# A change to a kernel

A Trainium2 kernel in raw Bass. Each change is traced through the code before it is run; then its result is given, and at the end why.

## The inputs

From the reference program:

~~~python
D_MODEL = 1024
BATCH = 1
SEQ = 512
DEPTH = 2
HEAD_DIM = 64
D_MIX = D_MODEL
N_META = 16
BLOCK = 128
PAD = BLOCK - N_META
ROPE_THETA = 500000.0
ROPE_DIM = HEAD_DIM // 4
NEG = -1e30
DSA_HEADS = 4
IDX_HEADS = 4
IDX_DIM = 64
TOPK_MAX = 256
FOX_HEADS = 4
GLA_HEADS = 4
GLA_DK = 64
GLA_DV = 128
GLA_RANK = 16
GLA_TAU = 16.0
GLA_CHUNK = 64
D_FF = ((8 * D_MODEL + 3 * 256 - 1) // (3 * 256)) * 256
IN_SPLITS = (
    DSA_HEADS * HEAD_DIM, HEAD_DIM, HEAD_DIM,
    IDX_HEADS * IDX_DIM, IDX_HEADS, IDX_DIM,
    FOX_HEADS * HEAD_DIM, FOX_HEADS * HEAD_DIM, FOX_HEADS * HEAD_DIM, FOX_HEADS,
    GLA_HEADS * GLA_DK, GLA_HEADS * GLA_DK, GLA_HEADS * GLA_DV, GLA_HEADS * GLA_DV, GLA_RANK,
)
N_IN = sum(IN_SPLITS)
kernel_name = 'hybrid_dsa_fox_gla_block'
_drawn_inputs = setup_inputs
def setup_inputs(seed: int = 0) -> dict:
    key = jax.random.key(seed)
    ks = jax.random.split(key, 16)
    f32 = jnp.float32
    def normal(k, shape, scale):
        return jax.random.normal(k, shape, f32) * scale
    def gain(k, shape):
        return 1.0 + 0.02 * jax.random.normal(k, shape, f32)
    return {
        'x': normal(ks[0], (BATCH, SEQ, D_MODEL), 1.0),
        'meta_tokens': normal(ks[1], (N_META, D_MODEL), 1.0),
        'attn_norm': gain(ks[2], (DEPTH, D_MODEL)),
        'w_in': normal(ks[3], (DEPTH, D_MODEL, N_IN), D_MODEL ** -0.5),
        'dsa_q_norm': gain(ks[4], (DEPTH, HEAD_DIM)),
        'dsa_k_norm': gain(ks[5], (DEPTH, HEAD_DIM)),
        'fox_q_norm': gain(ks[6], (DEPTH, HEAD_DIM)),
        'fox_k_norm': gain(ks[7], (DEPTH, HEAD_DIM)),
        'fox_f_bias': 2.0 + normal(ks[8], (DEPTH, FOX_HEADS), 0.1),
        'gla_gate_w2': normal(ks[9], (DEPTH, GLA_RANK, GLA_HEADS * GLA_DK), GLA_RANK ** -0.5),
        'gla_gate_b': normal(ks[10], (DEPTH, GLA_HEADS * GLA_DK), 0.1),
        'gla_out_norm': gain(ks[11], (DEPTH, GLA_DV)),
        'w_out': normal(ks[12], (DEPTH, D_MIX, D_MODEL), D_MIX ** -0.5),
        'ffn_norm': gain(ks[13], (DEPTH, D_MODEL)),
        'w_gate_up': normal(ks[14], (DEPTH, D_MODEL, 2 * D_FF), D_MODEL ** -0.5),
        'w_down': normal(ks[15], (DEPTH, D_FF, D_MODEL), D_FF ** -0.5),
    }
def setup_inputs(seed=0):
    import zlib
    import numpy as np
    out = dict(_drawn_inputs(seed))
    spreads = {}
    factors = {'dsa_q_norm': 8.0,
     'dsa_k_norm': 8.0,
     'fox_q_norm': 8.0,
     'fox_k_norm': 8.0,
     'gla_out_norm': 4.125}
    for name, (base, spread) in spreads.items():
        noise = np.random.default_rng([zlib.crc32(name.encode()), seed]).standard_normal(out[name].shape)
        drawn = base * np.exp(spread * noise) if base else spread * noise
        out[name] = jnp.asarray(drawn.astype(out[name].dtype))
    for name, factor in factors.items():
        out[name] = (out[name] * factor).astype(out[name].dtype)
    return out
~~~

## The kernel

This version passes the check below. Parts that the changes do not touch are left out, as marked.

~~~python
from contextlib import ExitStack
import numpy as np
import concourse.bass as bass
from concourse import mybir
F32 = mybir.dt.float32
F32R = mybir.dt.float32r
BF16 = mybir.dt.bfloat16
I32 = mybir.dt.int32
ALU = mybir.AluOpType
ACT = mybir.ActivationFunctionType
AX = mybir.AxisListType
DEPTH, D, SEQ, META = 2, 1024, 512, 16
NB = 5
BLK = -(-(META + SEQ) // NB)
N = -(-NB * BLK // 4) * 4
HALF = N // 2
NT = META + SEQ
CUT = NT // 2
QB = 128
NQ = 1 + SEQ // QB
KT = D // 128
# ... lines 22 to 28 left out
DKIK, IQ, SMALL, DQ, FQ, FK, FV, GQ, GK, GV, GG = 0, 1, 3, 4, 6, 8, 10, 12, 14, 16, 20
N_PROJ, N_OUT, N_GU, N_DN = 24, KT, 2, 3 * KT
UNITS = N_PROJ + N_OUT + N_GU + N_DN
# ... lines 32 to 44 left out
ACC_FFN = 2 + N_OUT + 1
EARLY_HID = 7
ROW_DV, ROW_LR, ROW_FF, ROW_IW = 0, 64, 96, 100
P_ATT, P_FFN, P_DQ, P_DK, P_FQ, P_FK, P_GO, P_GB, P_FB, P_W2 = 0, 8, 16, 17, 18, 19, 20, 21, 23, 24
P_NEXT = P_W2 + 256
N_PAR = P_NEXT + KT
C_ID, C_ONE, C_BLK, C_ROT, C_COS, C_SIN = 0, 128, 256, 384, 512, 512 + N
# ... lines 52 to 61 left out
PLACES = (IQ, IQ + 1, SMALL, FV, GV, GV + 1, GV + 2, GV + 3, DQ, DQ + 1, FQ, FQ + 1, GG, GG + 1, GG + 2, GG + 3,
# ... lines 63 to 70 left out
    return slice(0, QB if i else META)
PE, ACTE, DVEE, POOLE, DMAE = "PE", "ACT", "DVE", "POOL", "DMA"
ENGINES = (PE, ACTE, DVEE, POOLE, DMAE)
PIECES = 3
QUERY_UNITS = (DQ, DQ + 1, IQ, IQ + 1, FQ, FQ + 1, GQ, GQ + 1, GG, GG + 1, GG + 2, GG + 3)
def proj_halves(l):
# ... lines 77 to 82 stand in the diff
    return slice(hf * CUT, (hf + 1) * CUT)
ATTENDED = [[(g, i) for g, i in ATTEND_ORDER if i or l < DEPTH - 1] for l in range(DEPTH)]
HEADS = [[(g, i, h) for g, i in ATTENDED[l] for h in range(4)] for l in range(DEPTH)]
TURNED = [[(g, i, h) for g, i, h in HEADS[l] if i] for l in range(DEPTH)]
NORM_ORDER = [DKIK, DQ, DQ + 1, FQ, FQ + 1, FK, FK + 1] + [GV + h for h in range(4)]
SPLIT_SQUARES = (FQ, FQ + 1, FK, FK + 1, GV, GV + 1, GV + 2, GV + 3)
ROPED = ((DKIK, IQ, IQ + 1), (DQ, DQ + 1))
# ... lines 90 to 95 stand in the diff
MASKS = 12
CLEARED = {"clear_fox": 5, "clear_even": 8, "clear_gla_even": 9, "clear_gla_odd": 10}
def square_step(k):
    return ("square_parts" if k in SPLIT_SQUARES else "square", k)
def chains_of_steps(l):
    choose = []
# ... lines 102 to 104 left out
    return {
        "proj": [("proj", k, hf, p) for k, hf in proj_halves(l) for p in range(PIECES)],
        "prenorm": [("prenorm", 0)],
        "square": [square_step(k) for k in NORM_ORDER],
# ... lines 109 to 116 left out
        "turn_tile": [("turn_tile", k) for k in (SMALL, FV, FV + 1, GV, GV + 1, GV + 2, GV + 3)],
# ... lines 118 to 139 left out
PROJ_AT = [{s: n for n, s in enumerate(proj_halves(l))} for l in range(DEPTH)]
AUX_KINDS = ("prenorm", "norm", "rope", "turn_tile", "gate", "index", "logits", "turn", "meta_turn", "turn_k", "gla_att", "gla_out",
             "gla_kv", "back")
WIDE_KINDS = ("prenorm", "norm", "rope", "turn_tile", "gate", "turn_k", "gla_att", "gla_out")
# ... lines 144 to 146 left out
class Places:
    def __init__(self):
        self.last, self.begun = {}, [0] * RING
    def take(self, job, at):
        width = width_of(job)
        before = {}
        for b in range(at, at + width):
            if b in self.last:
                first, n = self.last[b]
                before[first] = max(n, before.get(first, 0))
        self.begun[at] += 1
        for b in range(at, at + width):
# ... lines 159 to 171 stand in the diff
     DMAE: "AEEAEAGAAEAEAGAAAAAAAAAAAAAAAAA"},
    {PE: "AAAAAABAAADAAAAAAAAAFLAAAAADAAMMAMADAMMAMAFMMAAADMMAAAAADAAAAADAAAAAAXXXAAAYYXAAMMaAMADMAAAAALLAAAXA"
        "PAAPAAAAZYZYXXAZYXAAAaAAAAAZYXbALAZYXZAAYXZYXZbYXAAMAaARRALMAPPALAAAAAALASTSARATRASTSdRATZYXTZYXZAYX"
        "ZYbXdADadZZAYYXADXZYZbXAYXZYXaZYXZDZYAYXdbXZYXZaZYYdXZbXYdZXYaZXYZXZYXYbDZYZYZaZdbfdffff",
     ACTE: "BACADAALPACIIHIDHMMAMCIDAMCMMAMMDMMCIIAJDCIIOADCJAXXXYYJXMaMMADMJALLAPXAPPYYXYXXAaAYPLYXYXYYKXXMaXAL"
          "MPPALALTUTATeTYUXYTAXYCYeXXDeaCYYUDYXXAYXCaYYXXDXYYUXYXaeYYeXXYeXAaXYYXCVXYYXDYVYVaVee",
     DVEE: "AAADAAAFPAIIHIADMHMMIADMNMAMFMMANDAIINANDNAIINAODAXXXNANXMMMMANNNNDANNNNNANNNANXNANNANNXXPXAPAPAPcXA"
# ... lines 179 to 189 left out
ON = {
    "prenorm": (PE, ACTE), "square": (ACTE,), "square_parts": (ACTE, POOLE), "norm": (PE, ACTE, DVEE),
    "gather": (DMAE,), "rope": (PE, DVEE), "spread": (DMAE,), "split_k": (ACTE, DVEE),
# ... lines 193 to 205 left out
    _, k, hf, p = step
# ... lines 207 to 229 left out
PARTS = [(slice(0, CUT), slice(CUT, NT))] * (DEPTH - 1) + [(slice(META, META + SEQ),)]
TOKEN_HALVES = [(slice(0, CUT), slice(CUT, NT))] * (DEPTH - 1) + [(slice(META, META + SEQ // 2), slice(META + SEQ // 2, META + SEQ))]
HALF_WIDTH = [CUT] * (DEPTH - 1) + [SEQ // 2]
class LayerSems:
    def __init__(self, sem, l):
# ... lines 235 to 279 left out
        self.acc_free = sem(f"acc_free_of{l}")
# ... lines 281 to 308 left out
def hybrid_block(nc, hT, weights, groups, params, consts, out):
    with ExitStack() as ctx:
        def sb(name, shape, dt=F32, scope=ctx):
            return scope.enter_context(nc.sbuf_tensor(name, shape, dt))
        def sem(name):
            return ctx.enter_context(nc.semaphore(name))
# ... lines 315 to 322 left out
        raw = sb("raw", [128, 2, KT, 128])
        whi = sb("whi", [128, 2, KT, 128], F32R)
        wlo = sb("wlo", [128, 2, KT, 128], F32R)
# ... lines 326 to 333 left out
        with ExitStack() as rounded_ones:
            sb("before_ones", [128, C_ONE], F32, rounded_ones)
            ones_r = sb("ones_r", [128, C_ROT - C_ONE], F32R, rounded_ones)
        cst = sb("cst", [128, N_CST])
        par_all = sb("par_all", [128, DEPTH, N_PAR])
# ... lines 339 to 342 left out
        sqb = sb("sqb", [128, 2, N])
        with ExitStack() as split_sums:
            sum_parts = sb("sum_parts", [128, 2, N], F32R, split_sums)
        rnb = sb("rnb", [128, 2, N])
        rstd = sb("rstd", [128, NT])
# ... lines 348 to 385 left out
        with ExitStack() as ffn:
# ... lines 387 to 389 left out
            with ExitStack() as form_sums:
                sb("before_forms", [128, 4, BLOCK], F32, form_sums)
                odd_x = sb("odd_x", [128, NT], F32, form_sums)
            with ExitStack() as form_sums:
                sb("before_sums", [128, 4, BLOCK], F32, form_sums)
                sb("beside_odd_x", [128, NT], F32, form_sums)
                form_sum = sb("form_sum", [128, 4, CUT], F32, form_sums)
            with ExitStack() as odd_groups:
# ... lines 398 to 403 left out
                s0 = sb("s0", [128, CUT], F32, odd_groups)
            hhi = sb("hhi", [128, MF, NT], F32R, ffn)
            fhi = sb("fhi", [128, PAIRS, 4, CUT], F32R, ffn)
            flo = sb("flo", [128, PAIRS, 4, CUT], F32R, ffn)
        ps = ctx.enter_context(nc.psum_tensor("ps", [128, 8 * 512], F32))
        gain_loaded = sem("gain_loaded")
        par_rest = sem("par_rest")
# ... lines 411 to 418 stand in the diff
        half_done = sem("half_done")
        xhi_ready = sem("xhi_ready")
        ones_rounded = sem("ones_rounded")
        x_ready = sem("x_ready")
        h_done = sem("h_done")
        stored = sem("stored")
        layer = [LayerSems(sem, l) for l in range(DEPTH)]
# ... lines 426 to 428 left out
        def bank(b, n, rows=slice(0, 128)):
            return ps[rows, b * 512:b * 512 + n]
# ... lines 431 to 436 left out
        def wide(l, b):
            return two_banks(b, CUT) if len(PARTS[l]) == 2 else bank(b, SEQ)
# ... lines 439 to 457 left out
        def place(k):
            return PLACES.index(k)
        def pair(k):
            return slice(place(k), place(k) + 2)
        def gla_q(hd):
            return place((GQ if hd % 2 else FK) + hd // 2)
        def split_q(n):
# ... lines 465 to 470 stand in the diff
            if n % 2:
                return raw4[:, 0], hi_a, sums_a, sums_lo_a, lo_raw_a
            return raw4[:, 1], hi_b, sums_b, sums_lo_b, lo_raw_b
        def group_banks(n):
            v = 4 * (n % 2)
# ... lines 476 to 481 left out
        def _(sp):
            def load_unit(n, b):
                sp.wait_ge(split_done, n + 1)
                sp.dma_start(raw[:, b].rearrange("p k n -> p (k n)"), weights[n]).then_inc(raw_loaded[b], 16)
            def load_h(k):
                sp.dma_start(h[:, k], hT[k * 128:(k + 1) * 128, :]).then_inc(h_loaded[k], 16)
            load_h(0)
            load_unit(0, 0)
            sp.dma_start(cst[:, 0:C_BLK], consts[:, 0:C_BLK]).then_inc(ones_loaded, 16)
# ... lines 491 to 494 left out
            sp.dma_start(par_all[:, 0, P_FFN:], params[0, :, P_FFN:]).then_inc(par_rest, 16)
            for l in range(1, DEPTH):
                sp.dma_start(par_all[:, l], params[l]).then_inc(par_rest, 16)
            for b in range(2):
                load_unit(2 + b, b)
            for l in range(DEPTH):
                ev, g0 = layer[l], l * GROUPS_7
                def proj(k, hf, p):
# ... lines 503 to 525 left out
                def load_group(n):
                    if n == 1:
                        sp.wait_ge(ev.acc_free, 2 + 1)
# ... lines 529 to 547 left out
            for k in range(KT):
                sp.wait_ge(layer[-1].acc_free, ACC_FFN + k + 1)
# ... lines 550 to 553 left out
            sp.wait_ge(layer[-1].acc_free, ACC_FFN + KT + 1)
# ... lines 555 to 557 left out
        def _(pool):
            pool.sem_inc(split_done, 2)
            def split_unit(n, b):
                pool.wait_ge(hi_done, n + 1)
                nc.gpsimd.tensor_tensor(wlo[:, b], raw[:, b], whi[:, b].bitcast(F32),
                                        ALU.subtract).then_inc(split_done, 1)
            for l in range(DEPTH):
                ev, g0 = layer[l], l * GROUPS_7
                split, zeroed = [2 + l * UNITS], [0]
                def proj(k, hf, p):
# ... lines 568 to 576 left out
                def masks():
                    if l:
                        pool.wait_ge(half_done, 4 + 2 * l * UNITS)
                    pool.wait_ge(cst_loaded, 16)
                    pool.wait_ge(split_done, 2 + split[0])
                    nc.gpsimd.memset(lr_parts[:].bitcast(F32), 0.0).then_inc(ev.masks_ready, 1)
                    nc.gpsimd.memset(causal16[:, 0:NT - QB], 0.0).then_inc(ev.masks_ready, 1)
                    pool.wait_ge(ev.masks_ready, 2)
                    nc.gpsimd.tensor_copy(causal16[:, NT - QB:], cols(C_CAU, QB)).then_inc(ev.masks_ready, 1)
# ... lines 586 to 599 left out
                def clear_fox():
                    pool.wait_ge(split_done, 2 + split[0])
# ... lines 602 to 606 left out
                def spread_sums():
                    pool.wait_ge(split_done, 2 + split[0])
# ... lines 609 to 614 left out
                def clear_even():
                    pool.wait_ge(split_done, 2 + split[0])
# ... lines 617 to 620 left out
                def clear_gla_even():
                    pool.wait_ge(split_done, 2 + split[0])
                    pool.wait_ge(ev.parted, 6)
                    cleared(nc.gpsimd.memset(feat[64:128, pair(FK)], 0.0))
                def clear_gla_odd():
                    pool.wait_ge(split_done, 2 + split[0])
                    pool.wait_ge(ev.even_q_ready, 1)
                    cleared(nc.gpsimd.memset(feat[0:64, pair(GQ)], 0.0))
                def square(k):
                    pool.wait_ge(ev.sq_whole, SPLIT_SQUARES.index(k) + 1)
                    pool.wait_ge(ev.sq_ready, SQUARES[k] + 1)
# ... lines 632 to 640 stand in the diff
                    split_unit(l * UNITS + n, n % 2)
        @block.tensor
        def _(pe):
            pe.sem_inc(half_done, 4)
            for l in range(DEPTH):
                ev, par, g0 = layer[l], par_all[:, l], l * GROUPS_7
                ident, ones = cols(C_ID, 128), cols(C_ONE, 128)
                def job_begin(job):
                    p, _, before = AUX[l][job]
                    for q, n in before:
                        pe.wait_ge(ev.job_taken[q], n)
                    return 4 + p, ev.job_done[p]
# ... lines 653 to 655 left out
                def high_pass(n, b, bank_no, cut, x, ks, first=False):
                    for k in ks:
                        for t in range(2):
                            nc.tensor.matmul(bank(bank_no, cut.stop - cut.start), whi[:, b, k % KT], x(k)[t][:, cut],
                                             start=(first and k == ks[0] and t == 0), stop=False)
                def low_pass(n, b, bank_no, cut, x, ks, last=False):
                    for k in ks:
                        ins = nc.tensor.matmul(bank(bank_no, cut.stop - cut.start), wlo[:, b, k % KT], x(k)[0][:, cut],
                                               start=False, stop=(last and k == ks[-1]))
                    return ins
                def unit_part(b, n, bank_no, hf, parts, x, order=range(KT), first=True, last=True, waits={}):
                    if hf == 0:
                        pe.wait_ge(hi_done, l * UNITS + (n + 1))
                    for k in order:
                        for w in waits.get(k, ()):
                            pe.wait_ge(*w)
                        high_pass(n, b, bank_no, parts[hf], x, (k,), first and k == order[0])
                    if hf == 0:
                        pe.wait_ge(split_done, l * UNITS + (n + 3))
                    low_pass(n, b, bank_no, parts[hf], x, order, last).then_inc(half_done, 2 // len(parts))
                def x_tiles(k):
# ... lines 677 to 679 left out
                def prenorm(which):
                    b0, done = job_begin(("prenorm", which))
                    if which == 0:
                        pe.wait_ge(h_done, l * KT + KT)
                    else:
                        pe.wait_ge(ev.sum_split, 1)
                        for hf, cut in enumerate(PARTS[l]):
                            for part in range(2):
                                ins = nc.tensor.matmul(bank(b0 + hf, cut.stop - cut.start), ones_r[:, 0:128],
                                                       sum_parts[:, part, cut], start=(part == 0), stop=(part == 1))
# ... lines 690 to 734 stand in the diff
                        if q >= 3:
                            k3, hf3 = proj_halves(l)[q - 3]
# ... lines 737 to 744 stand in the diff
                    if begins:
                        pe.wait_ge(split_done, l * UNITS + (k + 3))
                    for n in range(KT):
                        ins = nc.tensor.matmul(o, wlo[:, k % 2, n], xhi[:, n, cut], start=False, stop=(n == KT - 1))
                    ins.then_inc(half_done, 2 if proj_first(l, k) else 1)
                def norm(k):
                    b0, done = job_begin(("norm", k))
                    pe.wait_ge(ones_rounded, 1)
                    at = C_BLK - C_ONE if k < GV else 0
# ... lines 754 to 757 left out
                    for hf in range(2):
                        half = slice(hf * HALF, (hf + 1) * HALF)
                        if k in SPLIT_SQUARES:
                            for part in range(2):
                                ins = nc.tensor.matmul(bank(b0 + hf, HALF), ones_r[:, at:at + 128], sq_parts[:, part, half],
                                                       start=(part == 0), stop=(part == 1))
                        else:
                            ins = nc.tensor.matmul(bank(b0 + hf, HALF), ones_r[:, at:at + 128].bitcast(F32),
                                                   sqb[:, SQUARES[k] % 2, half], start=True, stop=True)
                    ins.then_inc(done, 1)
                def rope(n):
                    b0, done = job_begin(("rope", n))
# ... lines 770 to 774 left out
                    ins.then_inc(done, 1)
                def turn_tile(k):
                    b0, done = job_begin(("turn_tile", k))
# ... lines 778 to 785 left out
                    ins.then_inc(done, 1)
                def turn_k(t):
                    b0, done = job_begin(("turn_k", t))
                    pe.wait_ge(ev.decayed, 2)
                    turn_blocks(feat[:, place(GK + t), :], b0, done)
                def turn_blocks(src, b0, done):
# ... lines 792 to 794 left out
                    ins.then_inc(done, 1)
                def gate(t):
                    b0, done = job_begin(("gate", t))
# ... lines 798 to 802 left out
                    ins.then_inc(done, 1)
# ... lines 804 to 811 left out
                def index(i, hd):
                    b0, done = job_begin(("index", i, hd))
# ... lines 814 to 816 left out
                    split_products(slice(0, QB), keys_at(b0, n), n, split_q(hd)[:, tokens_of(i)], 1).then_inc(done, 1)
                def logits(g, i, hd):
                    b0, done = job_begin(("logits", g, i, hd))
                    n = keys_to(i)
                    at = keys_at(b0, n)
                    if g == 0:
                        pe.wait_ge(ev.key_split, 4)
                        pe.wait_ge(ev.query_split, 4 + hd + 1)
                        split_products(rows_of(i), at, n, split_q(4 + hd)[:, tokens_of(i)], 0).then_inc(done, 1)
# ... lines 826 to 833 left out
                    ins.then_inc(done, 1)
                def turn(g, i, hd):
                    b0, done = job_begin(("turn", g, i, hd))
# ... lines 837 to 841 left out
                    ins.then_inc(done, 1)
# ... lines 843 to 857 left out
                def meta_turn(g, i):
                    b0, done = job_begin(("meta_turn", g, i))
                    pe.wait_ge(ev.probs_ready, LOGITS[l][(g, i, 3)] + 1)
                    rows = rows_of(i).stop
                    nc.tensor.transpose(bank(b0, rows), p_meta[0:rows, GROUPS[l][(g, i)] % 2].rearrange("p h c -> p (h c)"),
                                        cols(C_ID, rows, slice(0, rows))).then_inc(done, 1)
# ... lines 864 to 869 left out
                def back(g, i):
                    b0, done = job_begin(("back", g, i))
# ... lines 872 to 876 left out
                    ins.then_inc(done, 1)
# ... lines 878 to 880 left out
                def gla_att(c):
                    b0, done = job_begin(("gla_att", c))
# ... lines 883 to 889 left out
                    ins.then_inc(done, 1)
                def gla_out(c):
                    b0, done = job_begin(("gla_out", c))
                    wait_taken(("gla_att", c))
                    if c == 0:
                        for t in range(4):
                            wait_taken(("turn_tile", GV + t))
# ... lines 897 to 905 left out
                    ins.then_inc(done, 1)
                def gla_kv(c):
                    b0, done = job_begin(("gla_kv", c))
                    if c == 0:
                        for t in range(2):
                            wait_taken(("turn_k", t))
                        for t in range(4):
                            wait_taken(("turn_tile", GV + t))
# ... lines 914 to 917 left out
                    ins.then_inc(done, 1)
# ... lines 919 to 921 left out
                def out(part):
                    if part < 2:
# ... lines 924 to 926 left out
                        pe.wait_ge(hi_done, l * UNITS + (U_OUT + part + 1))
                        pe.wait_ge(split_done, l * UNITS + (U_OUT + part + 3))
# ... lines 929 to 944 left out
                    for n in range(2):
                        for hf in range(len(parts)):
                            ks = mixer_tiles[1] if (n, hf) in early else range(KT)
                            high_pass(n, n, 2 * n + hf, parts[hf], mix_tiles, ks, (n, hf) not in early)
                            low_pass(n, n, 2 * n + hf, parts[hf], mix_tiles, ks, True).then_inc(half_done, 2 // len(parts))
# ... lines 950 to 957 left out
                with pe.Fori(1, N_OUT // 2) as j:
                    for b in range(2):
                        pe.wait_ge(ev.acc_free, j * 2 + (b + 1))
                        for hf in range(len(parts)):
                            unit_part(b, j * 2 + (U_OUT + b), 2 * b + hf, hf, parts, mix_tiles)
                for ks in (range(KT - 1), (KT - 1,)):
                    for n in range(2):
                        pe.wait_ge(ev.acc_free, N_OUT + n + 1)
                        pe.wait_ge(hi_done, l * UNITS + (U_GU + n + 1))
                        for hf in range(len(parts)):
                            for k in ks:
                                pe.wait_ge(x_ready, l * (2 * KT) + (KT + k + 1))
                                high_pass(n, n, 2 * n + hf, parts[hf], x_tiles, (k,), k == 0)
                for n in range(2):
                    pe.wait_ge(split_done, l * UNITS + (U_GU + n + 3))
                    for hf in range(len(parts)):
                        low_pass(n, n, 2 * n + hf, parts[hf], x_tiles, range(KT), True).then_inc(half_done, 2 // len(parts))
# ... lines 975 to 1011 left out
                for n in range(1, GROUPS_7 + 1):
                    _, hi, _, sums_lo, lo_raw = group_slot(n)
                    at, seen = group_banks(n), 3 * (g0 + n - 1)
                    if n == 2:
                        pe.wait_ge(ev.acc_free, ACC_FFN)
# ... lines 1017 to 1047 left out
                with pe.Fori(1, KT // 2) as j:
                    for b in range(2):
                        pe.wait_ge(ev.acc_free, j * 2 + (ACC_FFN + b - 1))
                        for s, kts in enumerate(DN_PARTS):
# ... lines 1052 to 1056 left out
        def _(act):
            act.dma_start(par_all[:, 0, P_ATT:P_ATT + KT], params[0, :, P_ATT:P_ATT + KT]).then_inc(gain_loaded, 16)
            for k in (1, 3, 5, 7):
                act.dma_start(h[:, k], hT[k * 128:(k + 1) * 128, :]).then_inc(h_loaded[k], 16)
            nc.scalar.preload_act_table_set("natural_log_exp_and_others")
            eps, eps64 = cols(C_EPS, 1), cols(C_EPS64, 1)
            def x_high(k, gain, of=slice(0, NT)):
                nc.scalar.activation(xhi[:, k, of], h[:, k, of], ACT.Copy, scale=gain).then_inc(xhi_ready, 1)
            def square_of(k, slot, of=slice(0, NT)):
                return nc.scalar.activation(sqb[:, slot, of], h[:, k, of], ACT.Square)
# ... lines 1067 to 1082 stand in the diff
                half0 = l * (2 * UNITS) + 4
                raw0 = l * (8 * UNITS)
                own = [0]
                def round_unit(n, slot):
                    act.wait_ge(half_done, n * 2 + (half0 - 2))
                    act.wait_ge(raw_loaded[slot], (n - slot) * 8 + (raw0 + 16))
                    round_slot(slot)
# ... lines 1090 to 1102 left out
                def prenorm(which):
                    act.wait_ge(cst_loaded, 16)
                    m = l if which else 0
                    rsqrt_mean(("prenorm", which), D, rstd[:], m)
                    nc.scalar.activation(rstd[:, TOKENS[m]], rstd[:, TOKENS[m]], ACT.Exp, scale=-0.5).then_inc(ev.rstd_ready, 1)
                def proj(k, hf, p):
                    round_unit(k + 2, k % 2)
                def square(k):
# ... lines 1111 to 1120 left out
                    elif n == 0 and l == 0:
                        act.wait_ge(cst_loaded, 16)
                        act.wait_ge(ones_loaded, 16)
                        nc.scalar.activation(ones_r[:], cst[:, C_ONE:C_ROT], ACT.Copy).then_inc(ones_rounded, 1)
                    if k in SPLIT_SQUARES:
                        nc.scalar.activation(sqb[:, 0], feat[:, place(k)], ACT.Square).then_inc(ev.sq_whole, 1)
                        nc.scalar.activation(sq_parts[:, 1], feat[:, place(k)], ACT.Square).then_inc(ev.sq_ready, 1)
                    else:
                        nc.scalar.activation(sqb[:, n % 2], feat[:, place(k)], ACT.Square).then_inc(ev.sq_ready, 1)
# ... lines 1130 to 1141 left out
                def split_q_hi(n):
# ... lines 1143 to 1149 left out
                    nc.scalar.activation(split_q(n)[r], feat[r, place(k), 0:NT], ACT.Copy).then_inc(ev.query_hi, 1)
# ... lines 1151 to 1243 left out
                def turn(g, i, hd):
# ... lines 1245 to 1248 left out
                    nc.scalar.activation(probs_t[:, t % 2, 0:i].rearrange("p j q -> p (j q)"), bank(b0, i * QB), ACT.Copy).then_inc(taken, 1)
                def meta_turn(g, i):
# ... lines 1251 to 1254 left out
                    nc.scalar.activation(p_meta_t[:, n % 2, rows], bank(b0, rows.stop), ACT.Copy).then_inc(taken, 1)
# ... lines 1256 to 1261 left out
                def silu(hd):
                    act.wait_ge(ev.feat_ready, 2 * (GG + hd) + 2)
# ... lines 1264 to 1272 left out
                def mixed(g, i):
# ... lines 1274 to 1278 left out
                    nc.scalar.activation(mix_hi[:, 2 * g:2 * g + 2, tokens_of(i)],
                                         bank(b0, 2 * QB).rearrange("p (t q) -> p t q", t=2)[:, :, rows_of(i)], ACT.Copy).then_inc(ev.mixed_hi, 1)
                def gla_mix(hd):
                    act.wait_ge(ev.gla_mixed, hd + 1)
                    nc.scalar.activation(mix_hi[:, 4 + hd], feat[:, place(GG + hd)], ACT.Copy).then_inc(ev.gla_hi, 1)
# ... lines 1284 to 1295 left out
                def raw_high(n):
                    raw_blocks, hi, _, _, _ = group_slot(n)
                    act.wait_ge(sv.group_loaded[n % 2], 16 * loads_before(l, n))
                    if n == 2:
                        act.wait_ge(half_done, half0 + 2 * (U_GU + 2))
# ... lines 1301 to 1311 left out
                for m in range(KT):
                    if m < KT - 1:
                        round_unit(U_OUT + m + 2, m % 2)
                    act.wait_ge(ev.acc_free, 2 + m + 1)
# ... lines 1316 to 1320 left out
                    else:
                        wait_done(("norm", GV + 3))
                    square_of(m, m % 2, of).then_inc(ev.sq_ready, 1)
# ... lines 1324 to 1333 left out
                nc.scalar.activation(sum_parts[:, 0, of], rstd[:, of], ACT.Copy).then_inc(ev.sum_hi, 1)
# ... lines 1335 to 1337 left out
                def snapshot(n, product, bank_name, to):
                    act.wait_ge(sv.product_done, done_at(l, n, product))
                    nc.scalar.activation(to, bank(group_banks(n)[bank_name], width), ACT.Copy).then_inc(sv.snapped, 1)
# ... lines 1341 to 1387 left out
                for m in range(KT):
                    for v in ahead.get(m, (3 * m + 2, 3 * m + 3, 3 * m + 4)):
                        if l < DEPTH - 1 or U_DN + v < UNITS:
                            round_unit(U_DN + v, v % 2)
                    act.wait_ge(ev.acc_free, ACC_FFN + m + 1)
                    if l < DEPTH - 1:
                        x_high(m, par[:, P_NEXT + m:P_NEXT + m + 1])
                        act.wait_ge(h_done, l * KT + (KT + m - 1))
                        square_of(m, m % 2).then_inc(ev.sq_ready, 1)
                    if m == 1:
                        round_unit(U_DN + 7, 1)
        @block.vector
        def _(dve):
            def x_low(k, gain, n, of=slice(0, NT)):
                dve.wait_ge(xhi_ready, n + 1)
# ... lines 1403 to 1415 stand in the diff
                half0 = l * (2 * UNITS) + 4
                own = [0]
                def chain(ins):
                    own[0] += 1
                    ins.then_inc(ev.dve_step, 1)
                    dve.wait_ge(ev.dve_step, own[0])
                dve.sem_inc(ev.acc_free, 2)
                chain(nc.vector.memset(feat[:, :, NT:N], 0.0))
# ... lines 1424 to 1428 left out
                    return 4 + p, ev.job_taken[p], n
                def proj(k, hf, p):
                    if (k, hf) == proj_halves(l)[0]:
                        dve.wait_ge(ev.rstd_ready, 1)
                    if k == GG and hf == proj_first(l, k):
# ... lines 1434 to 1440 stand in the diff
                    dve.wait_ge(ev.rn_ready, n + 1)
                    dve.wait_ge(ev.feat_ready, 2 * k + 2)
                    if k < GV:
                        rows = slice(0, 64) if k == DKIK else slice(0, 128)
                        g = NORMED[k]
                        nc.vector.scalar_tensor_tensor(feat[rows, place(k)], feat[rows, place(k)], par[rows, g:g + 1], rnb[rows, n % 2],
                                                       ALU.mult, ALU.mult).then_inc(ev.normed, 1)
                    else:
                        nc.vector.scalar_tensor_tensor(feat[:, place(k)], feat[:, place(k)], par[:, P_GO:P_GO + 1], rnb[:, n % 2],
                                                       ALU.mult, ALU.mult).then_inc(ev.normed, 1)
                    dve.wait_ge(ev.normed, n + 1)
                def rope(n):
# ... lines 1453 to 1456 left out
                    nc.vector.tensor_tensor(halves(other), two_banks(b0)[rows], halves(cols(C_SIN, N, rows)), ALU.mult).then_inc(taken, 1)
                    chain(nc.vector.tensor_tensor(x, x, cols(C_COS, N, rows), ALU.mult))
                    dve.wait_ge(taken, m)
                    nc.vector.tensor_tensor(x, x, other, ALU.add).then_inc(ev.roped, 1)
                def split_k(m):
                    dve.wait_ge(ev.key_hi, 4 - 2 * m)
                    r = head_rows(m)
                    for hh in (m, 1 - m):
                        nc.vector.tensor_tensor(kk[head_rows(hh), 2 * m + 1, 0:NT], feat[r, place(DKIK), 0:NT],
                                                kk[r, 2 * m, 0:NT].bitcast(F32), ALU.subtract).then_inc(ev.key_split, 1)
                def split_q_lo(n):
# ... lines 1468 to 1470 left out
                    nc.vector.tensor_tensor(split_q(n)[head_rows(1 - hh)], feat[r, place(k), 0:NT], split_q(n)[r].bitcast(F32),
                                            ALU.subtract).then_inc(ev.query_split, 1)
# ... lines 1473 to 1476 left out
                def gate_sum(t):
                    for c in range(NB):
                        of = feat[:, place(GG + 2 + t), block_of(c)]
                        own[0] += 1
                        nc.vector.tensor_tensor_scan(feat[:, place(GG + t), block_of(c)], of, of, 0.0, ALU.add, ALU.min).then_inc(ev.dve_step, 1)
                    dve.wait_ge(ev.dve_step, own[0])
                def gate_arg():
# ... lines 1484 to 1486 left out
                    nc.vector.tensor_tensor(coef[:, :, 0:NB - 1], coef[:, :, 0:NB - 1], mid[:, :, 1:NB], ALU.add).then_inc(ev.decay_arg, 1)
# ... lines 1488 to 1495 left out
                def gate_split():
                    low = slice(ROW_LR, ROW_LR + RANK)
                    dve.wait_ge(ev.gate_hi, 1)
                    nc.vector.tensor_tensor(w2_parts[low], par[low, P_W2:P_W2 + 256], w2_parts[low].bitcast(F32),
                                            ALU.subtract).then_inc(ev.gate_parts, 1)
                    dve.wait_ge(ev.gate_hi, 2)
                    nc.vector.tensor_tensor(lr_parts[32:32 + RANK], feat[low, place(SMALL)], lr_parts[low].bitcast(F32),
                                            ALU.subtract).then_inc(ev.gate_parts, 1)
                def fox_log():
# ... lines 1505 to 1507 left out
                    nc.vector.tensor_tensor_scan(fox_gate(), xnb[fox_rows, 1], xnb[fox_rows, 1], 0.0, ALU.add, ALU.min).then_inc(ev.fox_ready, 1)
                def decays():
                    dve.wait_ge(ev.decay_exp, 2)
                    dve.wait_ge(ev.feat_ready, 2 * (GK + 1) + 2)
                    nc.vector.scalar_tensor_tensor(feat[:, pair(GQ)], feat[:, pair(GQ)], 0.125, feat[:, pair(GG)],
                                                   ALU.mult, ALU.mult).then_inc(ev.decayed, 1)
                    nc.vector.tensor_tensor(feat[:, pair(GK)], feat[:, pair(GK)], feat[:, pair(GG + 2)],
                                            ALU.mult).then_inc(ev.decayed, 1)
# ... lines 1516 to 1553 left out
                def select(i):
                    nk = keys_to(i)
                    sc = score[:, i % 2, 0:nk]
                    if nk - TOPK <= 16:
# ... lines 1558 to 1567 left out
                        nc.vector.scalar_tensor_tensor(sc, sc, NEG, causal_to(nk), ALU.mult, ALU.add).then_inc(ev.selected, 1)
                    else:
                        chain(nc.vector.tensor_scalar(score[:, i % 2, 0:nk], score[:, i % 2, 0:nk], TAKEN / 2, NEG, ALU.is_gt, ALU.mult))
                        nc.vector.tensor_tensor(score[:, i % 2, tokens_of(i)], score[:, i % 2, tokens_of(i)],
                                                causal16[:, NT - QB:], ALU.add).then_inc(ev.selected, 1)
                    dve.wait_ge(ev.selected, i)
                def logits(g, i, hd):
# ... lines 1575 to 1589 left out
                    nc.vector.tensor_tensor_reduce(probs[rows, u % 3, 0:nk], ps[rows, at:at + nk], hide, -1.0, -TAKEN,
                                                   ALU.add, ALU.min, stat[rows, 0, w:w + 1]).then_inc(taken, 1)
                def scale(g, i):
# ... lines 1593 to 1599 left out
                    nc.vector.tensor_tensor(o_tok[rows].rearrange("p (h d) -> p h d", h=4), o[:, :, 0:64],
                                            stat[rows, 1, w:w + 4].rearrange("p (h a) -> p h a", a=1)
                                            .broadcast_to([rows.stop, 4, 64]), ALU.mult).then_inc(ev.heads_ready, 1)
                def mixed(g, i):
# ... lines 1604 to 1606 left out
                    nc.vector.tensor_tensor(mix_lo[:, tiles, tokens_of(i)],
                                            bank(b0, 2 * QB).rearrange("p (t q) -> p t q", t=2)[:, :, rows_of(i)],
                                            mix_hi[:, tiles, tokens_of(i)].bitcast(F32), ALU.subtract).then_inc(taken, 1)
# ... lines 1610 to 1618 left out
                def gla_kv(c):
# ... lines 1620 to 1635 left out
                    nc.vector.tensor_tensor(new, new, coef[:, :, c:c + 1].broadcast_to([128, 2, 128]),
                                            ALU.mult).then_inc(ev.state_ready, 1)
                    dve.wait_ge(ev.state_ready, c + 1)
                def silu(hd):
                    dve.wait_ge(ev.sigmoid_ready, hd + 1)
                    dve.wait_ge(ev.feat_ready, 2 * (GG + hd) + 2)
                    nc.vector.tensor_tensor(feat[:, place(GG + hd)], feat[:, place(GG + hd)], xnb[:, hd % 2], ALU.mult).then_inc(ev.silu_done, 1)
                def gla_mix(hd):
                    dve.wait_ge(ev.silu_done, 4)
                    nc.vector.tensor_tensor(feat[:, place(GG + hd)], feat[:, place(GV + hd)], feat[:, place(GG + hd)], ALU.mult).then_inc(ev.gla_mixed, 1)
# ... lines 1646 to 1678 left out
                def split_unit(n, b):
                    dve.wait_ge(hi_done, l * UNITS + n + 1)
                    nc.vector.tensor_tensor(wlo[:, b], raw[:, b], whi[:, b].bitcast(F32), ALU.subtract).then_inc(split_done, 1)
# ... lines 1682 to 1922 left out
~~~

## The check

Each version is built for the chip and then run in the instruction-level simulator with its race detector on. The run must end, and the outputs must be finite and agree with the reference within bounds. A version can fail by a data race, a semaphore race, a deadlock, NaN or inf, wrong values, a read of memory that it has not written, or a refusal by the build. The simulator fills memory that was never written with NaN and refuses most reads of bytes that still belong to an earlier tile.

## Change 1, to the kernel above

~~~diff
--- before.py
+++ after.py
@@ -77,6 +77,9 @@
     return [(k, hf) for k in range(N_PROJ) for hf in range(2) if hf or l < DEPTH - 1 or k not in QUERY_UNITS]
 def proj_first(l, k):
     return 1 if l == DEPTH - 1 and k in QUERY_UNITS else 0
+def proj_bank(l, k, hf):
+    q = PROJ_AT[l][(k, hf)]
+    return q if l == 0 and q < 4 else q % 3
 def proj_cut(l, k, hf):
     if proj_first(l, k):
         return slice(META, META + SEQ)
@@ -90,6 +93,8 @@
 ROPE_ORDER = ROPED[0] + ROPED[1]
 ROPE_ROWS = (slice(48, 64), slice(112, 128))
 SPLIT_Q = [(IQ, 0), (IQ, 1), (IQ + 1, 0), (IQ + 1, 1), (DQ, 0), (DQ, 1), (DQ + 1, 0), (DQ + 1, 1)]
+START = (0, 1, 3, 2, 5, 4, 7, 6)
+START_UNITS = 2
 SPLIT_AFTER = {2: 2, 4: 4, 6: 6}
 PARTED = (FQ, FQ + 1, FK, FK + 1)
 CLEARS = ("masks", "clear_fox", "spread_sums", "clear_even", "clear_gla_even", "clear_gla_odd")
@@ -159,13 +164,13 @@
             self.last[b] = (at, self.begun[at])
         return at, self.begun[at], sorted(before.items())
 STEPS_OF = (
-    {PE: "AAABAAAAAADAAAAAAAAAAAAAFAAAAAALAAAAAAAAADAMAMAADAMAMAMMAAMMFMMADAAAAAAAAADAAAAPPAAXXAAXAADAAXALAAaA"
+    {PE: "AAABAAAAAAAAAAAADAAAAAAAFAAAAAALAAAAAAAAADAMAMAADAMAMAMMAAMMFMMADAAAAAAAAADAAAAPPAAXXAAXAADAAXALAAaA"
         "ALbAAdAADAAAAAXXXAXXAXAaXAYXAYAbMXAMaAdAMAAAMZYZAXYXZAYXZYXbAAdAAAAZYXZAZAYXALPZAAARRAAPLAYXAYXMAaMa"
         "bAAAdLZZYAXYXZZbYXYAdZYAZZXXYXAAYLXATSARSAaAATRATRASSATTaZbYXAdZDZYXYXAADZYXZbYAdADZAYaAAZDYZAAXXZXb"
         "AYdXAYXAAaAZYXZYXZYXZbYadZYZYZfZbfdfff",
      ACTE: "BACDAAAPLAHHICIDAMMCIIDMAMCMMMMMMDJACOADIICJPPIIAPXXDAXXLJaALCeDAJXXXXXXAXaYYXMMaeXAMMYYXYXYePAYXXKY"
           "AXXLPAPLYXYMaXaMALeYYXXYXeYYYXXXLAXTYaTAUTTTCYaXeDCXYXYDCAYXeDCYYUDYaAXXXeYUXXYaAYUXYXVYXYVVVYeYae",
-     DVEE: "AAADAAAAFAAPAAHHIIADAMMIIADMMAMMMMFNDANANANOADIIANIIAXXXANNXNADNNANNcNANNNADNNANXXXPXXXAXePXMMcMMXAA"
+     DVEE: "AAAADAAAFAAPAAHHIIADAMMIIADMMAMMMMFNDANANANOADIIANIIAXXXANNXNADNNANNcNANNNADNNANXXXPXXXAXePXMMcMMXAA"
           "NNANNXXPcPXXAAeePAXXANNNANRRNNAXMMXMNMcANNeAXNXcXNeNNXXXANXNNSSARNANRNNRSSANUNcXNeNXDXNANDcXNeNDANNU"
           "DAXXXcXeAXUAXUXVVXWcVVWWWece",
      POOLE: "AAQAQAAAACACAQQCAAACAQAAAQAAAAACCCACAA",
@@ -411,8 +416,7 @@
         ones_loaded = sem("ones_loaded")
         cst_loaded = sem("cst_loaded")
         h_loaded = [sem(f"h_loaded{k}") for k in range(KT)]
-        sq_even = sem("sq_even")
-        sq_odd = sem("sq_odd")
+        squared = sem("squared")
         raw_loaded = [sem("raw_loaded0"), sem("raw_loaded1")]
         hi_done = sem("hi_done")
         split_done = sem("split_done")
@@ -465,6 +469,8 @@
             tile = (q_split[:, 0], q_split[:, 1], mix_hi[:, place(IQ)], q_keys, mix_hi[:, place(IQ + 1)], q_tables[:, 0],
                     mix_lo[:, place(DQ) - KT], q_tables[:, 1])[n]
             return tile[:, 0:NT]
+        def start_square(n):
+            return feat[:, place((GV, GG)[n // 4] + n % 4), 0:NT]
         def fox_q(hd):
             return q_odd[:, hd // 2] if hd % 2 else feat[:, place(FQ + hd // 2)]
         def group_slot(n):
@@ -632,9 +638,8 @@
                     nc.gpsimd.tensor_tensor(sq_parts[:, 0], sqb[:, 0], sq_parts[:, 1].bitcast(F32), ALU.subtract).then_inc(ev.sq_split, 1)
                 do = dict(proj=proj, square_parts=square, masks=masks, clear_fox=clear_fox, spread_sums=spread_sums, clear_even=clear_even,
                           clear_gla_even=clear_gla_even, clear_gla_odd=clear_gla_odd)
-                for b in range(2):
-                    if l == 0:
-                        split_unit(b, b)
+                if l == 0:
+                    pool.wait_ge(split_done, 2 + START_UNITS)
                 for step in ORDER[l][POOLE]:
                     do[step[0]](*step[1:])
                 for n in range(U_DN, UNITS + (2 if l < DEPTH - 1 else 0)):
@@ -690,45 +695,45 @@
                         ins.then_inc(done, 1)
                         return
                     for hf, cut in enumerate(PARTS[0]):
-                        ins = nc.tensor.matmul(bank(b0 + hf, cut.stop - cut.start), ones_r[:, 0:128].bitcast(F32), rnb[:, 0, cut],
+                        ins = nc.tensor.matmul(bank(b0 + hf, cut.stop - cut.start), ones_r[:, 0:128].bitcast(F32) if l else ones, rnb[:, 0, cut],
                                                start=True, stop=True)
                     ins.then_inc(done, 1)
                 def first_halves():
-                    halves_now = proj_halves(l)[:3 if l else 2]
+                    if l == 0:
+                        halves_now = proj_halves(l)[:2 * START_UNITS]
+                        for b in range(START_UNITS):
+                            pe.wait_ge(hi_done, b + 1)
+                            for i, k in enumerate(START):
+                                pe.wait_ge(x_ready, i + 1)
+                                for hf in range(2):
+                                    high_pass(b, b, proj_bank(l, b, hf), proj_cut(l, b, hf), x_tiles, (k,), i == 0)
+                        for b in range(START_UNITS):
+                            pe.wait_ge(split_done, b + 3)
+                            for hf in range(2):
+                                low_pass(b, b, proj_bank(l, b, hf), proj_cut(l, b, hf), x_tiles, range(KT), True).then_inc(half_done, 1)
+                            if b == 0:
+                                pe.wait_ge(ones_loaded, 16)
+                                prenorm(0)
+                        return [("proj", n, hf, p) for n, hf in halves_now for p in range(PIECES)] + [("prenorm", 0)]
+                    halves_now = proj_halves(l)[:3]
                     x_first = l * (2 * KT)
                     pe.wait_ge(hi_done, l * UNITS + 1)
-                    if l == 0:
-                        b0, done = job_begin(("prenorm", 0))
-                        for k in range(KT):
-                            pe.wait_ge(x_ready, x_first + k + 1)
-                            for n, hf in halves_now:
-                                high_pass(n, n, PROJ_AT[l][(n, hf)], proj_cut(l, n, hf), x_tiles, (k,), k == 0)
-                            if k == 0:
-                                pe.wait_ge(ones_loaded, 16)
-                            pe.wait_ge(sq_odd if k % 2 else sq_even, k // 2 + 1)
-                            square = (rnb if k % 2 else sqb)[:, k // 2 % 2]
-                            for hf, cut in enumerate(PARTS[0]):
-                                ins = nc.tensor.matmul(bank(b0 + hf, CUT), ones, square[:, cut], start=(k == 0), stop=(k == KT - 1))
-                            ins.then_inc(h_done, 1)
-                        pe.wait_ge(h_done, KT)
-                        pe.sem_inc(done, 1)
-                    else:
-                        for ks in (range(KT - 1), (KT - 1,)):
-                            for n, hf in halves_now:
-                                pe.wait_ge(layer[l - 1].acc_free, ACC_FFN + KT - 1 + PROJ_AT[l][(n, hf)] // 2)
-                                pe.wait_ge(hi_done, l * UNITS + n + 1)
-                                for k in ks:
-                                    pe.wait_ge(x_ready, x_first + k + 1)
-                                    high_pass(n, n, PROJ_AT[l][(n, hf)], proj_cut(l, n, hf), x_tiles, (k,), k == 0)
-                        prenorm(0)
+                    for ks in (range(KT - 1), (KT - 1,)):
+                        for n, hf in halves_now:
+                            pe.wait_ge(layer[l - 1].acc_free, ACC_FFN + KT - 1 + PROJ_AT[l][(n, hf)] // 2)
+                            pe.wait_ge(hi_done, l * UNITS + n + 1)
+                            for k in ks:
+                                pe.wait_ge(x_ready, x_first + k + 1)
+                                high_pass(n, n, proj_bank(l, n, hf), proj_cut(l, n, hf), x_tiles, (k,), k == 0)
+                    prenorm(0)
                     for n, hf in halves_now:
                         pe.wait_ge(split_done, l * UNITS + (n + 3))
-                        low_pass(n, n, PROJ_AT[l][(n, hf)], proj_cut(l, n, hf), x_tiles, range(KT), True).then_inc(half_done, 2 if proj_first(l, n) else 1)
+                        low_pass(n, n, proj_bank(l, n, hf), proj_cut(l, n, hf), x_tiles, range(KT), True).then_inc(half_done, 2 if proj_first(l, n) else 1)
                     return [("proj", n, hf, p) for n, hf in halves_now for p in range(PIECES)] + [("prenorm", 0)]
                 def proj(k, hf, p):
                     q, cut = PROJ_AT[l][(k, hf)], proj_cut(l, k, hf)
                     begins = hf == proj_first(l, k)
-                    o = bank(q % 3, cut.stop - cut.start)
+                    o = bank(proj_bank(l, k, hf), cut.stop - cut.start)
                     if p == 0:
                         if begins:
                             pe.wait_ge(hi_done, l * UNITS + (k + 1))
@@ -737,8 +742,6 @@
                             pe.wait_ge(ev.feat_ready, 2 * k3 + hf3 + 1)
                     if p < 2:
                         for n in range(p * KT // 2, (p + 1) * KT // 2):
-                            if q == 0:
-                                pe.wait_ge(x_ready, l * (2 * KT) + (n + 1))
                             nc.tensor.matmul(o, whi[:, k % 2, n], xhi[:, n, cut], start=(n == 0), stop=False)
                             nc.tensor.matmul(o, whi[:, k % 2, n], xlo[:, n, cut], start=False, stop=False)
                         return
@@ -1067,16 +1070,16 @@
             def round_slot(b):
                 return nc.scalar.activation(whi[:, b], raw[:, b], ACT.Copy).then_inc(hi_done, 1)
             act.wait_ge(gain_loaded, 16)
-            for k in range(KT):
+            for k in START:
                 act.wait_ge(h_loaded[k], 16)
                 x_high(k, par_all[:, 0, P_ATT + k:P_ATT + k + 1])
-                if k in (0, 5):
-                    act.wait_ge(raw_loaded[k // 5], 16)
-                    round_slot(k // 5)
-                if k % 2 == 0:
-                    if k >= 4:
-                        act.wait_ge(h_done, k - 3)
-                    square_of(k, k // 2 % 2).then_inc(sq_even, 1)
+                if k == 0:
+                    act.wait_ge(raw_loaded[0], 16)
+                    round_slot(0)
+            act.wait_ge(raw_loaded[1], 16)
+            round_slot(1)
+            for n, k in enumerate(START):
+                nc.scalar.activation(start_square(n), h[:, k], ACT.Square).then_inc(squared, 1)
             act.wait_ge(par_rest, 16 * DEPTH)
             for l in range(DEPTH):
                 ev, par, g0 = layer[l], par_all[:, l], l * GROUPS_7
@@ -1403,13 +1406,19 @@
                 nc.vector.scalar_tensor_tensor(xlo[:, k, of], h[:, k, of], gain, xhi[:, k, of].bitcast(F32), ALU.mult,
                                                ALU.subtract).then_inc(x_ready, 1)
             dve.wait_ge(gain_loaded, 16)
-            for k in range(KT):
-                if k % 2:
-                    dve.wait_ge(h_loaded[k], 16)
-                    if k >= 4:
-                        dve.wait_ge(h_done, k - 3)
-                    nc.vector.tensor_tensor(rnb[:, k // 2 % 2, 0:NT], h[:, k], h[:, k], ALU.mult).then_inc(sq_odd, 1)
-                x_low(k, par_all[:, 0, P_ATT + k:P_ATT + k + 1], k)
+            def split_first(b):
+                dve.wait_ge(hi_done, b + 1)
+                nc.vector.tensor_tensor(wlo[:, b], raw[:, b], whi[:, b].bitcast(F32), ALU.subtract).then_inc(split_done, 1)
+            for n, k in enumerate(START):
+                x_low(k, par_all[:, 0, P_ATT + k:P_ATT + k + 1], n)
+            split_first(0)
+            dve.wait_ge(squared, 2)
+            nc.vector.tensor_tensor(rnb[:, 0, 0:NT], start_square(0), start_square(1), ALU.add).then_inc(h_done, 2)
+            for n in range(2, KT):
+                dve.wait_ge(squared, n + 1)
+                dve.wait_ge(h_done, n)
+                nc.vector.tensor_tensor(rnb[:, 0, 0:NT], rnb[:, 0, 0:NT], start_square(n), ALU.add).then_inc(h_done, 1)
+            split_first(1)
             dve.wait_ge(par_rest, 16 * DEPTH)
             for l in range(DEPTH):
                 ev, par, g0 = layer[l], par_all[:, l], l * GROUPS_7
@@ -1434,7 +1443,7 @@
                         dve.wait_ge(ev.decayed, 2)
                     dve.wait_ge(half_done, half0 + (2 * k + hf + 1))
                     cut = proj_cut(l, k, hf)
-                    nc.vector.tensor_tensor(feat[:, place(k), cut], bank(PROJ_AT[l][(k, hf)] % 3, cut.stop - cut.start), rstd[:, cut],
+                    nc.vector.tensor_tensor(feat[:, place(k), cut], bank(proj_bank(l, k, hf), cut.stop - cut.start), rstd[:, cut],
                                             ALU.mult).then_inc(ev.feat_ready, 2 if proj_first(l, k) else 1)
                 def norm(k):
                     n = NORMS[k]
~~~

### Trace

1. The hunks, in order.
   - `proj_bank` is new. In layer 0 the first four halves take banks 0, 1, 2, 3; every other half takes q % 3.
   - `START` is a tile order and `START_UNITS` = 2.
   - In the layer 0 strings, the first PE "D" moves six letters later and the first DVE "D" one later.
   - Semaphores `sq_even` and `sq_odd` give way to `squared`.
   - `start_square(n)` names `feat` at GV..GV+3 and GG..GG+3, columns 0:NT.
   - Pool no longer splits units 0 and 1; it waits `split_done` >= 4.
   - PE `first_halves` has a new layer 0 path, and prenorm becomes two matmuls over `rnb[:, 0]`.
   - `proj` takes `proj_bank` and loses the `x_ready` wait at q == 0.
   - ACT's preamble rounds tiles in `START` order and squares into `feat`.
   - DVE's preamble makes `xlo`, `wlo` and the sum of squares.
   - DVE evacuates from `proj_bank`.

2. Banks in layer 0. `first_halves` writes (0,0), (0,1), (1,0), (1,1) to banks 0, 1, 2, 3. Aux jobs start at `4 + p`, so bank 3 is outside them. The wait is `feat_ready >= 2 * k3 + hf3 + 1` for q-3.
   - q=4, bank 1, previous user q=1: waits for q=1.
   - q=5, bank 2, previous user q=2: waits for q=2.
   - q=6, bank 0, previous user q=0: waits for q=3, which is stronger.
   - q=7, bank 1, previous user q=4: waits for q=4.
   
   A middle trip, q=20, has bank 2 and previous user q=17, which is q-3. Could `out` overwrite bank 3 while DVE reads it? PE itself has seen q=3 evacuated at q=6, long before `out`. In layer 1, `q % 3` for q = 0..2 gives what `PROJ_AT` gave.

3. Accumulation flags. `high_pass(..., (k,), i == 0)` sets start only for tile 0, t == 0, once in each of four different banks. The Trainium skill's PSUM page says a starting matmul clears bits only in its own bank over the written quadrants, so the four open groups do not disturb each other. `low_pass` ends each with stop. `half_done` climbs 4→5→6 for unit 0 and 7→8 for unit 1. DVE's waits 5, 6, 7, 8 match that order.

4. The x tiles. ACT runs `x_high` in the order 0,1,3,2,5,4,7,6, each after `h_loaded[k]`. DVE runs `x_low(k, ..., n)` in the same order and waits `xhi_ready >= n + 1`. First trip: tile 0, count 1. Third: tile 3, count 3. Last: tile 6, count 8. PE waits `x_ready >= i + 1` for the same k. Does the missing `h_loaded` wait on DVE matter? `xhi_ready` comes after ACT's wait for that tile, so the load is ordered. The removed q == 0 wait guarded a path that `first_halves` covers in both layers.

5. At the start, `split_done` now has increments from DVE as well as Pool. Could SP's waits 1 and 2 be met by a DVE increment? `split_first(0)` needs `hi_done` 1, which needs `raw_loaded[0]`, which needs SP to have passed its wait on Pool's `sem_inc(split_done, 2)`. So Pool's 2 precedes DVE's 3, and DVE makes 4 in its own order. Pool's `wait_ge(split_done, 2 + START_UNITS)` is 4, so its next split (5) comes after both. PE's waits 3 and 4, and SP's waits 3 and 4 for `load_unit(2, 0)` and `load_unit(3, 1)`, each have one possible source.

6. Slot reuse. `raw[:, 0]` is reloaded after `split_done` 3, which follows both ACT's rounding and DVE's subtraction. ACT rounds unit 2 after `half_done` >= 4 + 2 = 6 and `raw_loaded[0]` >= 32. Unit 3 needs `half_done` 8 and `raw_loaded[1]` >= 32. Pool's write of `wlo` slot 0 follows `hi_done` 3, hence the end of PE's low pass on unit 0.

7. The squares. ACT writes eight slices of `feat`, incrementing `squared` after each. `GV` and `GG` both stand in the printed head of `PLACES`, so all eight indices exist and are distinct. DVE waits `squared` 2, adds slices 0 and 1 into `rnb[:, 0, 0:NT]` and increments `h_done` by 2. At n=2 it waits `squared` 3 and `h_done` 2; at n=5, 6 and 5; at n=7, 8 and 7. The total is 8, equal to the `l * KT + KT` wait in `prenorm` and to the eight increments that PE used to give, so later `h_done` counts keep their base. The Trainium skill's VectorE page warns that in-order issue does not make a same-engine read-after-write safe; the `h_done` wait between adds supplies the order.

8. Are those `feat` bytes disturbed while in use? The memset covers only `NT:N`. The projection's evacuation into GV or GG is on DVE after `rstd_ready`, which depends on prenorm and hence on `h_done` 8 and `squared` 8. Both layer 0 halves then overwrite columns 0:NT. The allocation of `feat` is left out, but it must coexist with `xhi`, `xlo`, `whi`, `wlo`, `rstd` and constants during projection, which are among the buffers active here.

9. Prenorm. The lhs is `ones`, columns of `cst` loaded under `ones_loaded`, which PE awaits. `ones_r` occupies the same columns and is written by ACT in its first `square`, after ACT has waited for prenorm's `done`; PE's read is therefore over. Both operands are F32, as `ones` and `square` were. `rnb[:, 0]` is next written by the norm chain, after a PE norm job issued behind prenorm; the TensorE page states that matmuls complete in program order. `sqb` now has its first write in `square`, leaving no earlier reader to protect.

10. Deadlock. PE: high passes need all `x_ready` and `hi_done` 2, which ACT and DVE give without PE. Low pass 0 needs `split_done` 3, made right after the x_lows. Prenorm needs the adds, which need the ACT squares, which follow `round_slot(1)` and need nothing from PE. Low pass 1 needs `split_first(1)`, after the adds. No cycle appears.

11. The order strings. PE has 3 A, B, 12 A, D, 7 A, F; formerly 3 A, B, 6 A, D, 13 A, F. That is 22 A's before F both ways. The first 13 letters hold exactly the 12 pieces and prenorm that `first_halves` returns. D follows q=4. That q needs evacuation of q=1, `hi_done` 3 from ACT's A before C and D, and Pool's first split; none waits for the norm. DVE evacuates q=0..3, then waits in norm, and q=5's bank needs only q=2. Rope still comes after seven DVE evacuations. This closes too.

12. Weighing. No printed line yields a fault. The riskiest new accesses are the squares parked in `feat`, closed by `dve.wait_ge(squared, n + 1)` and by `rstd_ready` ahead of evacuation. The mixed increments of `split_done` are closed by Pool's wait for 4. What remains is unseen aliasing of `feat` and unseen use of the returned step list. The forecast is a pass.

Verdict before the run: it passes the check (chance of passing: 86 in 100).

### Result

The version passed the check. It also gave the right result on a Trainium2 chip.

## Why change 1 passed

A near version read memory that it had not written, or went out of bounds:

~~~text
RuntimeError: Attempt to read data for sbuf tensor ones_r (id: 22) accessed memory that's potentially conflicting with
  - cst (line 317, 
~~~

From that version to this one:

~~~diff
--- before.py
+++ after.py
@@ -696,5 +696,5 @@
                         return
                     for hf, cut in enumerate(PARTS[0]):
-                        ins = nc.tensor.matmul(bank(b0 + hf, cut.stop - cut.start), ones_r[:, 0:128].bitcast(F32), rnb[:, 0, cut],
+                        ins = nc.tensor.matmul(bank(b0 + hf, cut.stop - cut.start), ones_r[:, 0:128].bitcast(F32) if l else ones, rnb[:, 0, cut],
                                                start=True, stop=True)
                     ins.then_inc(done, 1)
~~~

The fragile place is the layer 0 `prenorm(0)`. `ones_r` is allocated over the columns `C_ONE` to `C_ROT` of `cst`, and first becomes a live tile when ACT runs `nc.scalar.activation(ones_r[:], cst[:, C_ONE:C_ROT], ACT.Copy)` in the first `square`. PE calls `prenorm(0)` from `first_halves`, before that step.

The near version read `ones_r[:, 0:128].bitcast(F32)` there in both layers. Its message names `ones_r` as conflicting with `cst`: the bytes still belonged to `cst`. The only line that differs adds `if l else ones`, so layer 0 reads them under the name their load used, after `pe.wait_ge(ones_loaded, 16)`. Layer 1 reads `ones_r`, which by then has been written. The rule, that in the simulator most reads must use the tile that currently owns the bytes, comes from the check's statement and the message.

In the kernel before the change, layer 0 summed squares with `ones` inside `first_halves`, and only layer 1 called `prenorm(0)`, so the `ones_r` line was never reached early.

On a chip the near version would likely read the same loaded constants; not run.

The trace in hindsight. The deciding step is 9: it names `ones`, its load under `ones_loaded`, the shared columns and ACT's later write, which is exactly what the near version broke. Step 12 ranks the squares parked in `feat` above this access, though the near run failed here.

Step 9's claim that ACT waited for prenorm's `done` rests on `rsqrt_mean`, which is left out; the printed ACT string does put prenorm before square. Step 8's view of `feat` rests on a left-out allocation, and step 11's reading of D and F on left-out chain names. The result settles the doubts of step 12, aliasing of `feat` and the returned step list, for this check and the reported chip run.

To carry over. When a change makes an earlier phase call a helper that once ran only later, check each aliased tile it reads: which name owns those bytes at the new first call, and which wait covers the write under that name.
